# A change to a kernel

A Trainium2 kernel in raw Bass. Each change is traced through the code before it is run; then its result is given, and at the end why.

## The inputs

From the reference program:

~~~python
D_MODEL = 1024
BATCH = 1
SEQ = 256
DEPTH = 2
DEC_BATCH = 1
DEC_SEQ = 64
PAST_LEN = 512
CHUNK = 64
POOL_WINDOWS = (2, 4, 8, 16)
N_POOL_GROUPS = len(POOL_WINDOWS)
POOL_GW = D_MODEL // N_POOL_GROUPS
POOL_BUF = max(POOL_WINDOWS) - 1
WINDOW = 128
N_BACK = WINDOW // CHUNK
HEAD_DIM = 64
N_HEADS = D_MODEL // HEAD_DIM
N_KV_HEADS = 4
GROUP = N_HEADS // N_KV_HEADS
D_FF = 7 * D_MODEL // 2
N_EXPERTS = 8
TOP_K = 2
PLE_DIM = 256
EPS = 1e-6
N_A = DEPTH // 2
N_B = DEPTH - N_A
N_DENSE = (DEPTH + 1) // 2
N_MOE = DEPTH // 2
NEG = -1e30
kernel_name = 'yoco_pool_swa_sink_stream_step'
_drawn_inputs = setup_inputs
def setup_inputs(seed: int = 0) -> dict:
    key = jax.random.key(seed)
    ks = iter(jax.random.split(key, 40))
    f32 = jnp.float32
    def nrm(shape, scale=1.0):
        return jax.random.normal(next(ks), shape, f32) * scale
    kv_buf = _kv_buf_len()
    kvw = N_KV_HEADS * HEAD_DIM
    qw = N_HEADS * HEAD_DIM
    return {
        'x_prompt': nrm((BATCH, SEQ, D_MODEL)),
        'x_sample': nrm((DEC_BATCH, DEC_SEQ, D_MODEL)),
        'state_pool': nrm((N_A, DEC_BATCH, POOL_BUF, D_MODEL)),
        'cache_k': nrm((DEC_BATCH, kv_buf, N_KV_HEADS, HEAD_DIM)),
        'cache_v': nrm((DEC_BATCH, kv_buf, N_KV_HEADS, HEAD_DIM)),
        'p_prompt': nrm((DEPTH, BATCH, SEQ, PLE_DIM)),
        'p_sample': nrm((DEPTH, DEC_BATCH, DEC_SEQ, PLE_DIM)),
        'g_mix': 1.0 + nrm((DEPTH, D_MODEL), 0.05),
        'g_ffn': 1.0 + nrm((DEPTH, D_MODEL), 0.05),
        'g_ple': 1.0 + nrm((DEPTH, D_MODEL), 0.05),
        'g_kv': 1.0 + nrm((D_MODEL,), 0.05),
        'g_final': 1.0 + nrm((D_MODEL,), 0.05),
        'w_pool': nrm((N_A, N_POOL_GROUPS, POOL_GW, POOL_GW), POOL_GW ** -0.5),
        'pool_scale': 1.0 + nrm((N_A, D_MODEL), 0.1),
        'w_q': nrm((N_B, D_MODEL, qw), D_MODEL ** -0.5),
        'b_q': nrm((N_B, qw), 0.02),
        'w_k': nrm((D_MODEL, kvw), D_MODEL ** -0.5),
        'b_k': nrm((kvw,), 0.02),
        'w_v': nrm((D_MODEL, kvw), D_MODEL ** -0.5),
        'b_v': nrm((kvw,), 0.02),
        'w_o': nrm((N_B, qw, D_MODEL), qw ** -0.5),
        'sinks': nrm((N_B, N_HEADS), 0.5),
        'w1_dense': nrm((N_DENSE, D_MODEL, D_FF), D_MODEL ** -0.5),
        'w3_dense': nrm((N_DENSE, D_MODEL, D_FF), D_MODEL ** -0.5),
        'w2_dense': nrm((N_DENSE, D_FF, D_MODEL), D_FF ** -0.5),
        'w_router': nrm((N_MOE, D_MODEL, N_EXPERTS), D_MODEL ** -0.5),
        'b_router': nrm((N_MOE, N_EXPERTS), 0.01),
        'w1_moe': nrm((N_MOE, N_EXPERTS, D_MODEL, D_FF), D_MODEL ** -0.5),
        'w3_moe': nrm((N_MOE, N_EXPERTS, D_MODEL, D_FF), D_MODEL ** -0.5),
        'w2_moe': nrm((N_MOE, N_EXPERTS, D_FF, D_MODEL), D_FF ** -0.5),
        'w_ple_proj': nrm((DEPTH, PLE_DIM, D_MODEL), PLE_DIM ** -0.5),
        'w_ple_gate': nrm((DEPTH, D_MODEL, D_MODEL), D_MODEL ** -0.5),
    }
def setup_inputs(seed=0):
    import zlib
    import numpy as np
    out = dict(_drawn_inputs(seed))
    spreads = {}
    factors = {'g_ple': 2.957, 'b_q': 8.0, 'b_k': 3.053, 'sinks': 34.518, 'b_router': 4.858, 'b_v': 2.674}
    for name, (base, spread) in spreads.items():
        noise = np.random.default_rng([zlib.crc32(name.encode()), seed]).standard_normal(out[name].shape)
        drawn = base * np.exp(spread * noise) if base else spread * noise
        out[name] = __import__('jax').numpy.asarray(drawn.astype(out[name].dtype))
    for name, factor in factors.items():
        out[name] = (out[name] * factor).astype(out[name].dtype)
    return out
~~~

## The kernel

This version passes the check below. Parts that the changes do not touch are left out, as marked.

~~~python
import concourse.bass as bass
from concourse import mybir
from contextlib import ExitStack
F32 = mybir.dt.float32
F32R = mybir.dt.float32r
BF16 = mybir.dt.bfloat16
I32 = mybir.dt.int32
U32 = mybir.dt.uint32
ALU = mybir.AluOpType
ACT = mybir.ActivationFunctionType
AX = mybir.AxisListType
P = 128
D, TP, TS = 1024, 256, 64
T = TP + TS
KC = D // P
FF = 3584
FC = FF // P
NE = 8
HIST = 15
WINDOWS = (2, 4, 8, 16)
BAND = P + HIST
PLE = 256
NEG = -1e30
EPS = 1e-6
G_MIX0, G_FFN0, G_PLE0, G_KV, G_MIX1, G_FFN1, G_PLE1, G_FIN, POOL_SC, B_Q, B_K, B_V = range(12)
NVEC = 12
UNIT, NRAW, NSPL = 2048, 6, 3
Q_POOL = 0
Q_UP = 1
NUP = FF // 256
Q_DOWN = Q_UP + 2 * NUP
Q_PROJ = Q_DOWN + NUP
Q_GATE = Q_PROJ + 1
Q_K, Q_V = Q_GATE + 4, Q_GATE + 5
Q_Q = Q_V + 1
Q_O = Q_Q + 4
Q_EMB = Q_O + 4
Q_MOE = Q_EMB + 1
NBK = 7
SEQ = [("g", 0), ("u", 0)]
# ... lines 41 to 43 left out
NU = 2 * len(SEQ)
POS = {s: 2 * n for n, s in enumerate(SEQ)}
QBANK = (4, 6, 4, 6)
PVBANK = (7, 4)
ORDS = ((4, 5, 6, 7, 0, 1, 2, 3), (0, 1, 2, 3, 4, 5, 6, 7))
EBANK = (4, 5, 6, 0, 2, 3, 7, 5)
STATB = {1: 7, 2: 7, 3: 7, 4: 7, 5: 7, 6: 7}
assert POS["d", 0] == KC
NSLOT = NU // 2 + 3
NBACK = NU - 20
assert NU % NRAW == 0 and NU % NSPL == 0 and NRAW % NSPL == 0
RND = NU // NRAW
def build(nc, A):
    ctx = ExitStack()
    with ctx:
        def sb(name, shape, dt=F32):
            return ctx.enter_context(nc.sbuf_tensor("s_" + name, shape, dt))
        def sem(name):
            return ctx.enter_context(nc.semaphore(name))
        PS = ctx.enter_context(nc.psum_tensor("PS", [P, 8, 512], F32))
        raw = sb("raw", [P, NRAW, UNIT])
        Sh, Sl = sb("Sh", [P, NSPL, UNIT], F32R), sb("Sl", [P, NSPL, UNIT], F32R)
        NA = 12 * T
        Ah, Al = sb("Ah", [P, NA], F32R), sb("Al", [P, NA], F32R)
        G = sb("G", [P, FC * T])
        xT = sb("xT", [P, KC, T])
        hT = sb("hT", [P, KC, T])
# ... lines 71 to 83 left out
        wr = sb("wr", [P, KC, NE])
        br = sb("br", [P, NE])
        lgT = sb("lgT", [NE, T])
# ... lines 87 to 105 left out
        PT = sb("PT", [P, T], F32R)
# ... lines 107 to 109 left out
        y_dram = nc.dram_tensor("y_dram", (T + P, D), F32, kind="Internal").ap()
        rows_dram = nc.dram_tensor("rows_dram", (T, D), F32, kind="Internal").ap()
        cnt = sb("cnt", [1, 4])
        extra = sb("extra", [1, 1], I32)
        def view(t, a, n, k=None):
            v = t[:, a:a + n]
            return v if k is None else v.rearrange("p (k n) -> p k n", k=k)
        sq3 = view(sq, 0, KC * T, KC)
        Ah3, Al3 = view(Ah, 0, KC * T, KC), view(Al, 0, KC * T, KC)
        PA = (KC * T, 3072)
# ... lines 120 to 126 left out
        def operand(a, s, c):
            return view(a, KC * T + T * c, T) if s == 3 and c < 3 else view(a, T * c, T)
        guT = view(G, 0, FC * T, FC)
        GUOFF = [2 * T * n for n in (5, 0, 1, 2, 5, 0, 2, 5)]
        sig, gtm, ep3s = view(G, 0, 2 * T, 2), view(G, 2 * T, 2 * T, 2), (view(G, 4 * T, KC * T, KC), sq3)
        xw, yrows = view(G, 4 * T, KC * T, KC), view(G, 12 * T, 3 * D, 3)
        def squared(k):
            return sq3 if k < 5 else hT
        NKEY = TP + 128 + TS
# ... lines 136 to 163 left out
        sq_ready, stat_done, std_ready, x_ready = sem("sq_ready"), sem("stat_done"), sem("std_ready"), sem("x_ready")
        sum_ready, sgr_ready, gm_ready, gsc_ready, kvs_ready, qs_ready = (sem(n) for n in ("sum_ready", "sgr_ready", "gm_ready", "gsc_ready", "kvs_ready", "qs_ready"))
        h_ready, hh_ready, hl_ready = sem("h_ready"), sem("hh_ready"), sem("hl_ready")
# ... lines 167 to 173 left out
        lgT_done, lgT_ready = sem("lgT_done"), sem("lgT_ready")
# ... lines 175 to 190 left out
        def _(sp):
            def load(q, src, r=0):
                if q >= NRAW:
                    sp.wait_ge(lo_ready, r * NRAW + (q - NRAW + 1))
                if not isinstance(r, int):
                    sp.sem_inc(slots_freed, 1)
                sp.dma_start(raw[:, q % NRAW, :], src).then_inc(raw_loaded[q % NRAW], 16)
            def trunk(q):
                load(q, A["w_trunk"][q])
            def trunk_at(q, r):
                load(q, A["w_trunk"][bass.ds(r * NRAW + q, 1)].rearrange("a p n -> p (a n)"), r)
            def expert(e, n, r=0):
                load(Q_MOE + n, A["w_moe"][bass.ds(e * NU + n, 1)].rearrange("a p n -> p (a n)"), r)
# ... lines 204 to 217 left out
            sp.dma_start(sinks[:, :], A["sinks"]).then_inc(small_loaded, 16)
            sp.dma_start(wr[:, :, :], A["w_router"].rearrange("(k p) n -> p k n", p=P)).then_inc(small_loaded, 16)
            sp.dma_start(pT[:, :].rearrange("p (k t) -> p k t", k=2), A["pT"][0].rearrange("(k p) t -> p k t", p=P)).then_inc(p_loaded, 16)
            with sp.Fori(0, 3) as i:
# ... lines 222 to 244 left out
            for half in range(2):
                for t in range(3):
                    r = TS if t == 2 else P
                    o = 512 * half
                    sp.wait_ge(hrow_ready, 3 * half + t + 1)
                    sp.dma_start(rows_dram[P * t:P * t + r, o:o + 512], hrow[0:r, t, o:o + 512]).then_inc(rows_stored, 16)
            sp.wait_ge(xrow_loaded, 16)
# ... lines 252 to 276 left out
        NCONST = 13
# ... lines 278 to 284 left out
            def step(ins):
                steps[0] += 1
                ins.then_inc(built, 1)
                pool.wait_ge(built, steps[0])
# ... lines 289 to 332 left out
            def gather_rows(count):
                pool.wait_ge(ix_ready, count)
                pool.sem_inc(fetch_begun, 1)
                pool.indirect_dma_start(xrow, None, rows_dram, bass.IndirectOffsetOnAxis(ix[:, 0:1], 0)).then_inc(xrow_loaded, 16)
# ... lines 337 to 358 left out
        def _(act):
# ... lines 360 to 363 left out
            def hi(q, r=0):
                act.wait_ge(raw_loaded[q % NRAW], r * 16 + 16 * (q // NRAW + 1))
                if q >= NSPL:
                    act.wait_ge(unit_done, r * NRAW + (q - NSPL + 1))
                for o in (0, UNIT // 2):
                    nc.scalar.activation(Sh[:, q % NSPL, o:o + UNIT // 2], raw[:, q % NRAW, o:o + UNIT // 2], ACT.Copy).then_inc(hi_ready, 1)
            tables = [0]
            def table(f):
                tables[0] += 1
                nc.scalar.activation(spare[:, tables[0]:tables[0] + 1], eps[:, :], f)
            def squares(k, c0, c1):
                for c in range(c0, c1):
                    act.wait_ge(x_ready, KC * (k - 1) + c + 1)
                    nc.scalar.activation(squared(k)[:, c, :], xT[:, c, :], ACT.Square).then_inc(sq_ready, 1)
            def root(k):
                act.wait_ge(stat_done, k + 1)
                nc.scalar.activation(std[:, :], PS[:, STATB[k], 0:T], ACT.Sqrt, bias=eps[:, :], scale=1.0 / D).then_inc(std_ready, 1)
            def root_columns(k):
                act.wait_ge(stat_done, k + 1)
                nc.scalar.activation(stdc[:, 0:2], PS[:, STATB[k], 0:2], ACT.Sqrt, bias=eps[:, :], scale=1.0 / D)
                nc.scalar.activation(stdc[0:TS, 2:3], PS[0:TS, STATB[k], 2:3], ACT.Sqrt, bias=eps[0:TS, :], scale=1.0 / D).then_inc(std_ready, 1)
            def weighted(g, k, c0, c1):
                out = hT if k == 4 else xw
                for c in range(c0, c1):
                    act.wait_ge(x_ready, KC * (k - 1) + c + 1)
                    nc.scalar.activation(out[:, c, :], xT[:, c, :], ACT.Copy, scale=vec[:, g, c:c + 1]).then_inc(h_ready, 1)
            def high_g(s, g, k, c0=0, c1=KC):
                for c in range(c0, c1):
                    act.wait_ge(x_ready, KC * (k - 1) + (c | (k == 1)) + 1)
                    nc.scalar.activation(operand(Ah, s, c), xT[:, c, :], ACT.Copy, scale=vec[:, g, c:c + 1]).then_inc(hh_ready, 1)
            act.wait_ge(consts, 2)
            table(ACT.Sqrt)
            for t in range(3):
                r = TS if t == 2 else P
# ... lines 398 to 402 left out
            for c in range(KC):
                act.wait_ge(band_done, c + 1)
                nc.scalar.activation(Ah3[:, c, :], PS[:, c, 0:T], ACT.Copy).then_inc(hh_ready, 1)
            hi(1)
            hi(2)
# ... lines 408 to 412 left out
            def silu(r, b):
                act.wait_ge(gm_ready, r * 3 + (b + 1))
                act.wait_ge(gu_ready, r * 6 + (2 * b + 2))
                nc.scalar.activation(sg, gmt, ACT.Silu).then_inc(silu_done, 2)
            def high_gu(d, src):
                o = GUOFF[d]
                nc.scalar.activation(view(Ah, o, 2 * T), src, ACT.Copy).then_inc(gh_ready, 1)
            def six_units(i, j0=0):
                for j in range(j0, 6):
                    if j % 2 == 0:
                        silu(i, j // 2)
                    hi(Q_UP + j + NSPL, i)
# ... lines 425 to 444 left out
            hi(Q_PROJ + 1)
            table(ACT.Sqrt)
            act.wait_ge(p_loaded, 16)
            nc.scalar.activation(view(Ah, PA[0], 2 * T), pT[:, :], ACT.Copy).then_inc(ph_ready, 1)
            def embedding(layer, q, n):
                if n < KC - 1:
                    act.wait_ge(part_done, 7 * (15 + layer) + n + 1)
                else:
                    act.wait_ge(unit_done, q + 1)
                c = ORDS[layer][n]
                nc.scalar.activation(ep3s[layer][:, c, :], PS[:, EBANK[n] if layer else c, 0:T], ACT.Copy).then_inc(eple_ready, 1)
            def gate_phase(layer, k, s, g, q, r, ahead):
                for c in range(KC):
# ... lines 458 to 462 left out
                squares(k, 0, KC)
                table(ACT.Sqrt)
                if ahead:
                    hi(q + 3, r)
# ... lines 467 to 478 left out
                if layer:
                    for c in (KC - 2, KC - 1):
                        squares(k + 1, c, c + 1)
                        weighted(G_FIN, k + 1, c, c + 1)
                    table(ACT.Sqrt)
                    root_columns(k + 1)
                    act.wait_ge(rs_ready, 2)
                    for t in range(3):
                        r = TS if t == 2 else P
                        act.wait_ge(hrow_done, 7 + t)
                        nc.scalar.activation(yrows[0:r, t, 0:512], PS[0:r, t, :], ACT.Copy, scale=rsc[0:r, t:t + 1]).then_inc(yfirst_ready, 1)
            gate_phase(0, 2, 2, G_PLE0, Q_PROJ, 0, True)
            act.wait_ge(unit_done, Q_PROJ + 5)
            high_g(3, G_KV, 3, 3, KC)
            squares(3, 0, KC)
            table(ACT.Sqrt)
            hi(Q_GATE + 6)
            for c in range(KC):
# ... lines 497 to 506 left out
            for a in range(2):
                nc.scalar.activation(kTt[:, a, 0:TP], hT[:, a, 0:TP], ACT.Identity, bias=vec[:, B_K, a:a + 1])
                nc.scalar.activation(kTt[:, a, TP + 128:NKEY], hT[:, a, TP:T], ACT.Identity,
                                     bias=vec[:, B_K, a:a + 1]).then_inc(k_ready, 1)
            act.wait_ge(kvs_ready, 2)
            for a in range(2):
                nc.scalar.activation(vT[:, a, :], hT[:, 2 + a, :], ACT.Identity, bias=vec[:, B_V, a:a + 1]).then_inc(vT_ready, 1)
            hi(Q_V + 3)
            act.wait_ge(p_loaded, 32)
            nc.scalar.activation(view(Ah, PA[1], 2 * T), pT[:, :], ACT.Copy).then_inc(ph_ready, 1)
            def query(u):
                act.wait_ge(qs_ready, u + 1)
                for c in (2 * u, 2 * u + 1):
                    nc.scalar.activation(qT[:, c, :], hT[:, 4 + 2 * (u % 2) + c % 2, :], ACT.Identity, bias=vec[:, B_Q, c:c + 1]).then_inc(q_ready, 1)
                if u < 3:
                    hi(Q_Q + u + 3)
            def exps(j):
                b0, o = 2 * (j % 2), 25 * (j % 2)
                neg, acc = st[:, o + 5:o + 10], st[:, o + 15:o + 20]
                act.wait_ge(max_ready, j + 1)
                if j >= 2:
                    act.wait_ge(pT_done, 2 * j - 2)
                for h in range(2):
                    nc.scalar.activation(pp[:, b0 + h, 0:256], PS[:, b0 + h, 0:256], ACT.Exp, scale=0.125,
                                         bias=neg[:, h:h + 1], accum_out=acc[:, h:h + 1])
                    nc.scalar.activation(pp[:, b0 + h, 256:384], PS[:, b0 + h, 256:384], ACT.Exp, scale=0.125,
                                         bias=neg[:, 2 + h:3 + h], accum_out=acc[:, 2 + h:3 + h])
                nc.scalar.activation(psm[:, j % 2, 0:192].rearrange("p (b n) -> p b n", b=2), PS[:, b0:b0 + 2, 384:480], ACT.Exp,
                                     scale=0.125, bias=neg[:, 4:5], accum_out=acc[:, 4:5])
                nc.scalar.activation(st[:, o + 20:o + 25], st[:, o + 10:o + 15], ACT.Exp).then_inc(exp_done, 1)
            def high_o(j):
                act.wait_ge(pv_done, j + 1)
                nc.scalar.activation(Ah3[:, j, :], PS[:, PVBANK[j % 2], 0:T], ACT.Copy).then_inc(oh_ready, 1)
            table(ACT.Exp)
            query(0)
            query(1)
            query(2)
            exps(0)
            exps(1)
            query(3)
            for j in range(KC):
                if 1 <= j < KC - 1:
                    exps(j + 1)
                for n in range(2):
                    act.wait_ge(pT_done, 2 * j + n + 1)
                    nc.scalar.activation(pTr[:, 2 * (j % 2) + n, :], PS[:, 5 + n, :], ACT.Copy).then_inc(pT_ready, 1)
                if j:
                    high_o(j - 1)
            high_o(KC - 1)
            hi(Q_O + 2)
            table(ACT.Sqrt)
            hi(Q_O + 3)
            for u in range(4):
                for c in (2 * u, 2 * u + 1):
                    squares(4, c, c + 1)
                    weighted(G_FFN1, 4, c, c + 1)
                if u < 2:
                    hi(Q_O + u + 4)
            act.wait_ge(lgT_done, 1)
            nc.scalar.activation(lgT[:, :], PS[0:NE, 1, 0:T], ACT.Copy).then_inc(lgT_ready, 1)
            root_columns(4)
            act.wait_ge(rs_ready, 1)
            for n in range(6):
                half, t = n // 3, n % 3
                r = TS if t == 2 else P
                act.wait_ge(hrow_done, n + 1)
                nc.scalar.activation(hrow[0:r, t, 512 * half:512 * half + 512], PS[0:r, EBANK[n], :], ACT.Copy,
                                     scale=rsc[0:r, t:t + 1]).then_inc(hrow_ready, 1)
            table(ACT.Exp)
            act.wait_ge(top_ready, 1)
            nc.scalar.activation(rt[:, :, 1], rt[:, :, 0], ACT.Exp).then_inc(gexp_ready, 1)
            embedding(1, Q_EMB, 0)
            embedding(1, Q_EMB, 1)
            table(ACT.Silu)
            def high_x(hf, count):
                act.wait_ge(gath_done, count)
                nc.scalar.activation(view(Ah, 512 * hf, 512), PS[:, 1 + 3 * hf, :], ACT.Copy).then_inc(xh_ready, 1)
            hi(Q_O + 6)
            for n in range(2, KC):
                embedding(1, Q_EMB, n)
            high_x(0, 1)
            high_x(1, 2)
            hi(Q_O + 7)
            act.wait_ge(routed, 1)
            m = act.value_load(extra[0:1, 0:1], min_val=0, max_val=2)
            def turn(at, last):
                def high_t(b):
                    act.wait_ge(t_done, at(NBK) + (b + 1))
                    nc.scalar.activation(view(Ah, 1024 + 512 * (b % 2), 512), PS[:, 0, :], ACT.Copy).then_inc(th_ready, 1)
                for n in range(NU):
                    kind, b = SEQ[n // 2]
                    if n % 2 and kind == "g":
                        act.wait_ge(unit_done, at(NU) + (Q_MOE + n + 1))
                        nc.scalar.activation(sgm[:, b % 2, :], PS[:, 2 + 2 * (b % 2), :], ACT.Silu).then_inc(msilu_done, 1)
                    if n % 2 == 0 and kind == "u" and b:
                        high_t(b - 1)
                    if n == NU - 4:
                        if not last:
                            high_x(0, at(2) + 3)
                            high_x(1, at(2) + 4)
                        high_t(NBK - 1)
                    if n == NU - 1:
                        act.wait_ge(unit_done, at(NU) + (Q_MOE + NU))
                        act.wait_ge(gs_ready, at(1) + 1)
                        if not last:
                            act.wait_ge(y_summed, at(16) + 64)
                        for hf in range(2):
                            if last:
                                nc.scalar.activation(view(ysh, 512 * hf, 512), PS[:, 6 + hf, :], ACT.Copy, scale=gs[:, 0:1]).then_inc(yh_ready, 1)
                            else:
                                nc.scalar.activation(yrow[:, 512 * hf:512 * hf + 512], PS[:, 6 + hf, :], ACT.Copy,
                                                     scale=gs[:, 0:1]).then_inc(y_ready, 1)
                    hi(Q_MOE + n + NSPL, at(RND))
# ... lines 620 to 625 left out
        def _(pe):
            def mm(out, w, m, start, stop, **kw):
                return nc.tensor.matmul(out, w, m, start=start, stop=stop, **kw)
            def mm3(out, wh, wl, xh, xl, start, stop, **kw):
                mm(out, wh, xh, start, False, **kw)
                mm(out, wh, xl, False, False, **kw)
                return mm(out, wl, xh, False, stop, **kw)
            def unit(q, k, r=0):
                pe.wait_ge(lo_ready, r * NRAW + (q + 1))
                return (s[:, q % NSPL, :].rearrange("p (k n) -> p k n", k=k) for s in (Sh, Sl))
            def dense(out, wh, wl, c, xh, xl, ready=None):
                for k in range(KC):
                    if ready:
                        pe.wait_ge(ready[0], ready[1] + k + 1)
                    last = mm3(out, wh[:, k, P * c:P * c + P], wl[:, k, P * c:P * c + P], xh[:, k, :], xl[:, k, :], k == 0, k == KC - 1)
                return last
            def norm(k):
                pe.wait_ge(sum_ready, k)
                mm(PS[:, STATB[k], 0:T], ones[:, :], squared(k)[:, 0, :], True, True).then_inc(stat_done, 1)
            def norm_columns(k):
                pe.wait_ge(sum_ready, k)
                for t in range(3):
                    r = TS if t == 2 else P
                    last = mm(PS[0:r, STATB[k], t:t + 1], squared(k)[:, 0, P * t:P * t + r], ones[:, 0:1], True, True)
                last.then_inc(stat_done, 1)
            def banded(t, c):
                g, r = c // 2, TS + HIST if t == 2 else P
                o, n, w = ((0, BAND, first), (P, P, steady), (TP, TS, tail))[t]
                return mm(PS[:, c, o:o + n], hrows[0:r, t, P * c:P * c + P], w[0:r, g, 0:n], t == 0, t == 2, skip_group_check=True)
            pe.sem_inc(stat_done, 1)
            pe.wait_ge(hrows_ready, 1)
# ... lines 657 to 665 left out
            def pooled(g):
                wh, wl = unit(Q_POOL, KC)
                pe.wait_ge(hl_ready, 2 * g + 2)
                for c in (2 * g, 2 * g + 1):
                    o = P * (c % 2)
                    for i in (2 * g, 2 * g + 1):
                        last = mm3(PS[:, c, 0:T], wh[:, i, o:o + P], wl[:, i, o:o + P], Ah3[:, i, :], Al3[:, i, :], i == 2 * g, i == 2 * g + 1)
                    last.then_inc(unit_done if c == KC - 1 else part_done, 1)
# ... lines 674 to 694 left out
            def chunk_by_chunk(q, banks, s, left=None):
                w = [tuple(unit(q + n, KC)) for n in range(len(banks))]
                for k in range(KC):
                    pe.wait_ge(hl_ready, KC * s + k + 1)
                    for (wh, wl), bank in zip(w, banks):
                        for f in range(2):
                            last = mm3(PS[:, bank + f, 0:T], wh[:, k, P * f:P * f + P], wl[:, k, P * f:P * f + P], operand(Ah, s, k), operand(Al, s, k),
                                       k == 0, k == KC - 1, skip_group_check=True)
                    if left is not None and k < KC - 1:
                        last.then_inc(left, 1)
                last.then_inc(unit_done, len(banks))
            def first_units():
                w = [tuple(unit(Q_UP, KC))]
                def part(n, k):
                    for f in range(2):
                        last = mm3(PS[:, 2 * n + f, 0:T], w[n][0][:, k, P * f:P * f + P], w[n][1][:, k, P * f:P * f + P], Ah3[:, k, :], Al3[:, k, :],
                                   k == 0, k == KC - 1, skip_group_check=True)
                    return last
                pe.wait_ge(x_ready, 2)
                for k in range(4):
# ... lines 715 to 734 left out
            def down_unit(d, r=0):
                wh, wl = unit(Q_DOWN + d, 2, r)
                pe.wait_ge(gl_ready, r * 6 + (d + 1))
                o = GUOFF[d]
                gh, gl = view(Ah, o, 2 * T, 2), view(Al, o, 2 * T, 2)
                for c in range(KC):
                    if d == 0 and c == 4:
                        pe.wait_ge(gu_ready, 2 * NUP + 2)
                    for f in range(2):
                        last = mm3(PS[:, (c + 4) % 8, 0:T], wh[:, f, P * c:P * c + P], wl[:, f, P * c:P * c + P], gh[:, f, :], gl[:, f, :],
                                   d == 0 and f == 0, True, skip_group_check=True)
                    last.then_inc(unit_done if c == KC - 1 else part_done, 1)
            down_unit(0)
            down_unit(1)
            with pe.Fori(0, 2) as i:
                for d in range(2, 8):
                    down_unit(d, i)
            def embed(layer, q, ns):
                wh, wl = unit(q, 2)
                pe.wait_ge(pl_ready, layer + 1)
                pAh, pAl = (view(x, PA[layer], 2 * T, 2) for x in (Ah, Al))
                for n in ns:
                    c = ORDS[layer][n]
                    bank = EBANK[n] if layer else c
                    if not layer:
                        pe.wait_ge(x_ready, KC + n + 1)
                    elif n < 6:
                        pe.wait_ge(hrow_ready, n + 1)
                    elif n == 7:
                        pe.wait_ge(eple_ready, KC + 2)
                    for i in range(2):
                        last = mm3(PS[:, bank, 0:T], wh[:, i, P * c:P * c + P], wl[:, i, P * c:P * c + P], pAh[:, i, :], pAl[:, i, :], i == 0, i == 1)
                    last.then_inc(unit_done if n == KC - 1 else part_done, 1)
            def gate_phase(layer, k, s, q, r):
                order = ORDS[layer]
                if not layer:
                    embed(layer, q, range(KC))
                for u in range(4):
                    wh, wl = unit(q + 1 + u, KC, r)
# ... lines 774 to 782 left out
                if layer:
                    def turned(t, c, bank):
                        r = TS if t == 2 else P
                        return nc.tensor.transpose(PS[0:r, bank, P * (c % 4):P * (c % 4) + P], xw[:, c, P * t:P * t + r], ident[:, :])
                    pe.wait_ge(h_ready, KC + 4)
                    for t in range(3):
                        for c in range(4):
                            last = turned(t, c, t)
                        last.then_inc(hrow_done, 1)
                    pe.wait_ge(h_ready, KC + 7)
                    for t in range(3):
                        for c in range(4, 7):
                            turned(t, c, 3 + t)
                    pe.wait_ge(gsc_ready, KC * 2)
                    norm_columns(k + 1)
                    pe.wait_ge(h_ready, KC + 8)
                    for t in range(3):
                        turned(t, 7, 3 + t).then_inc(hrow_done, 1)
# ... lines 801 to 805 left out
            def scores(j):
                a, b0 = j // 4, 2 * (j % 2)
                def part(b, half, c0, cols, q0, keys):
                    o = 64 * b
                    return mm(PS[64 * half:64 * half + 64, b0 + b, c0:c0 + cols], qT[o:o + 64, j, q0:q0 + 64],
                              kTt[o:o + 64, a, keys:keys + cols], True, True, skip_group_check=True)
                def sample(b, half):
                    o = 64 * b
                    return mm(PS[o:o + 64, b0 + half, 384:480], qT[o:o + 64, j, TP:T],
                              kTt[o:o + 64, a, TP + 96 * half:TP + 96 * half + 96], True, True, skip_group_check=True)
                sample(0, 1)
                sample(1, 0).then_inc(crossed, 1)
# ... lines 818 to 848 left out
                        for a in range(2):
                            o = 256 * (t % 2) + P * a
                            last = nc.tensor.transpose(PS[0:n, t // 2, o:o + P], vT[:, a, P * t:P * t + n], ident[:, :])
                    last.then_inc(vt_done, 1)
            def transposed(j):
                for n in range(2):
                    pe.wait_ge(p_ready, 2 * j + n + 1)
                    if j == 0:
                        pe.wait_ge(qs_ready, n + 3)
                    if j:
                        pe.wait_ge(pT_ready, 2 * j + n - 1)
                    for blk in range(4):
                        src = psm[:, j % 2, P * n:P * n + P] if blk == 3 else pp[:, 2 * (j % 2) + n, P * blk:P * blk + P]
                        last = nc.tensor.transpose(PS[:, 5 + n, P * blk:P * blk + P], src, ident[:, :])
                    last.then_inc(pT_done, 1)
            def outputs(j):
                a = j // 4
                pe.wait_ge(pT_ready, 2 * j + 2)
                if j >= 2:
                    pe.wait_ge(ol_ready, j - 1)
                for step in range(5):
                    for b in range(2):
                        o, h, bank = 64 * b, 2 * (j % 2) + b, PVBANK[j % 2]
                        vc = slice(64 * (2 * a + b), 64 * (2 * a + b) + 64)
                        if step < 2:
                            mm(PS[o:o + 64, bank, P:2 * P], vv[:, step, vc], pTr[:, h, P * step:P * step + P], step == 0, step == 1, skip_group_check=True)
                        elif step == 2:
                            mm(PS[o:o + 64, bank, 0:P], vv[:, 0, vc], pTr[:, h, 2 * P:3 * P], True, True, skip_group_check=True)
                        elif step == 3:
                            mm(PS[o:o + 64, bank, TP:T], vv[:, 3, vc], pTr[:, 2 * (j % 2), 384 + o:384 + o + 64], True, False, skip_group_check=True)
                        else:
                            last = mm(PS[o:o + 64, bank, TP:T], vv[0:64, 2, vc], pTr[0:64, 2 * (j % 2) + 1, 384 + o:384 + o + 64], False, True, skip_group_check=True)
                last.then_inc(pv_done, 1)
            for j in range(KC):
                if j < KC - 2:
                    pe.wait_ge(q_ready, j + 3)
                    pe.wait_ge(exp_done, j + 1)
                    scores(j + 2)
                transposed(j)
                if j:
                    outputs(j - 1)
            outputs(KC - 1)
            def rows(half):
                for t in range(3):
                    r = TS if t == 2 else P
                    for q in range(4):
                        last = nc.tensor.transpose(PS[0:r, EBANK[3 * half + t], P * q:P * q + P], hT[:, 4 * half + q, P * t:P * t + r], ident[:, :])
                    last.then_inc(hrow_done, 1)
            for u in range(4):
                wh, wl = unit(Q_O + u, KC)
                if u >= 2:
                    pe.wait_ge(x_ready, 3 * KC + 2 * u - 2)
                for f in range(2):
                    dense(PS[:, 2 * (u % 2) + f, 0:T], wh, wl, f, Ah3, Al3, (ol_ready, 0)).then_inc(unit_done if f else half_done, 1)
            pe.wait_ge(h_ready, 4)
            rows(0)
            pe.wait_ge(small_loaded, 48)
            pe.wait_ge(h_ready, 6)
            for k in range(KC):
                if k >= 6:
                    pe.wait_ge(h_ready, k + 1)
                last = mm(PS[0:NE, 1, 0:T], wr[:, k, :], hT[:, k, :], k == 0, k == KC - 1)
            last.then_inc(lgT_done, 1)
            norm_columns(4)
            pe.wait_ge(lgT_ready, 1)
            for t in range(3):
                r = TS if t == 2 else P
                last = nc.tensor.transpose(PS[0:r, 1, NE * t:NE * t + NE], lgT[:, P * t:P * t + r], ident[0:NE, 0:NE])
            last.then_inc(lg_done, 1)
            rows(1)
            pe.wait_ge(sel_ready, 1)
            for t in range(4):
                for i in range(min(t, 2) + 1):
                    w = trib if i == t else onesb
                    last = mm(PS[:, 1, 8 * t:8 * t + 8], w[:, :], sel[:, i, :], i == 0, i == min(t, 2))
            last.then_inc(pos_done, 1)
            def gather(count):
                pe.wait_ge(xrow_loaded, count * 16)
                for hf in range(2):
                    for c in range(4):
                        last = nc.tensor.transpose(PS[:, 1 + 3 * hf, P * c:P * c + P], xrow[:, 512 * hf + P * c:512 * hf + P * c + P], ident[:, :])
                    last.then_inc(gath_done, 1)
            def slot_info():
                for t in range(3):
                    last = mm(PS[:, 1, 0:5], Pm[:, t, :], tg[:, t, :], t == 0, t == 2)
                last.then_inc(slots_done, 1)
            embed(1, Q_EMB, range(1))
            pe.wait_ge(number_ready, 1)
            for t in range(3):
                last = mm(PS[:, 1, 0:2], Pm[:, t, :], tg[:, t, 0:2], t == 0, t == 2)
            last.then_inc(number_done, 1)
            embed(1, Q_EMB, range(1, KC))
            pe.wait_ge(P_ready, 1)
            slot_info()
            pe.wait_ge(eple_ready, KC + 1)
            pe.wait_ge(sn_ready, 1)
            gather(1)
            pe.wait_ge(eple_ready, KC + 8)
            pe.wait_ge(routed, 1)
            m = pe.value_load(extra[0:1, 0:1], min_val=0, max_val=2)
            def turn(at, last):
                def up(kind, b, h):
                    n = POS[kind, b] + h
                    bank = 2 + 2 * (b % 2) + (kind == "u")
                    if kind == "g" and b == 0:
                        pe.wait_ge(xl_ready, at(2) + (h + 1))
                    if kind == "g" and b != 1 and h == 0:
                        pe.wait_ge(gum_ready, at(NBK) + (b + 1 if b == 0 else b))
                    wh, wl = unit(Q_MOE + n, 4, at(RND))
                    for k in range(4):
                        done = mm3(PS[:, bank, :], xgh[:, 4 * h + k, :], xgl[:, 4 * h + k, :], wh[:, k, :], wl[:, k, :],
                                   h == 0 and k == 0, h == 1 and k == 3)
                    done.then_inc(unit_done, 1)
                def transposes(b):
                    pe.wait_ge(gum_ready, at(NBK) + (b + 2))
                    pe.wait_ge(tl_ready, at(NBK) + (b + 1))
                    for q in range(4):
                        done = nc.tensor.transpose(PS[:, 0, P * q:P * q + P], gum[:, b % 2, P * q:P * q + P], ident[:, :])
                    done.then_inc(t_done, 1)
                def down(b, h):
                    if h == 0:
                        pe.wait_ge(tl_ready, at(NBK) + (b + 2))
                    if b == 0 and h == 0:
                        pe.wait_ge(y_ready, at(2) + 2)
                    wh, wl = unit(Q_MOE + POS["d", b] + h, 2, at(RND))
                    for f in range(2):
                        if POS["d", b] + h == NU - 4 and f == 1:
                            transposes(NBK - 1)
                        for hf in range(2):
                            j = 4 * (b % 2) + 2 * h + f
                            done = mm3(PS[:, 6 + hf, :], gth[:, j, :], gtl[:, j, :], wh[:, f, 512 * hf:512 * hf + 512], wl[:, f, 512 * hf:512 * hf + 512],
                                       b == 0 and h == 0 and f == 0, b == NBK - 1 and h == 1 and f == 1)
                    done.then_inc(unit_done, 1)
                def earlier(c):
                    if c == 0:
                        pe.wait_ge(y_back, 48)
                    else:
                        pe.wait_ge(y_added, c)
                    for t in range(3):
                        r = TS if t == 2 else P
                        done = nc.tensor.transpose(PS[:, 1, P * t:P * t + r], yback[0:r, t, P * c:P * c + P], ident[0:r, 0:r])
                    done.then_inc(yT_done, 1)
# ... lines 991 to 1013 left out
            for c in range(KC):
                if c == KC // 2:
                    pe.wait_ge(yl_ready, 2)
                o = slice(P * c, P * c + P)
                mm(PS[:, c, 0:T], ysh[:, o], PT[:, :], True, False)
                mm(PS[:, c, 0:T], ysl[:, o], PT[:, :], False, True).then_inc(scat_done, 1)
            gate_phase(1, 5, 5, Q_MOE + NU - 1, end)
        @block.vector
        def _(v):
            links = [0]
            def link(ins):
                links[0] += 1
                ins.then_inc(chain, 1)
                v.wait_ge(chain, links[0])
            def lo(q, r=0):
                for half in range(2):
                    v.wait_ge(hi_ready, r * (2 * NRAW) + (2 * q + half + 1))
                    o = half * (UNIT // 2)
                    last = nc.vector.tensor_tensor(Sl[:, q % NSPL, o:o + UNIT // 2], raw[:, q % NRAW, o:o + UNIT // 2],
                                                   Sh[:, q % NSPL, o:o + UNIT // 2].bitcast(F32), ALU.subtract)
                last.then_inc(lo_ready, 1)
            def low(out, x, high, done):
                return nc.vector.tensor_tensor(out, x, high.bitcast(F32), ALU.subtract).then_inc(done, 1)
            def norm(k):
                v.wait_ge(std_ready, k + 1)
                link(nc.vector.reciprocal(rstd[:, :], std[:, :]))
            def low_g(s, g, c):
                v.wait_ge(hh_ready, KC * s + c + 1)
                nc.vector.scalar_tensor_tensor(out=operand(Al, s, c), in0=xT[:, c, :], scalar=vec[:, g, c:c + 1], in1=operand(Ah, s, c).bitcast(F32),
                                               op0=ALU.mult, op1=ALU.subtract).then_inc(hl_ready, 1)
            def tree(k):
                v.wait_ge(sq_ready, KC * k + KC)
                q3 = squared(k)
                for n in (4, 2):
                    link(nc.vector.tensor_tensor(q3[:, 0:n, :], q3[:, 0:n, :], q3[:, n:2 * n, :], ALU.add))
                nc.vector.tensor_tensor(q3[:, 0, :], q3[:, 0, :], q3[:, 1, :], ALU.add).then_inc(sum_ready, 1)
            def added(k, c):
                v.wait_ge(sq_ready, KC * k + c + 1)
                ins = nc.vector.tensor_tensor(squared(k)[:, 0, :], squared(k)[:, 0, :], squared(k)[:, c, :], ALU.add)
                if c < KC - 1:
                    link(ins)
                else:
                    ins.then_inc(sum_ready, 1)
# ... lines 1057 to 1064 left out
            def band(g, w):
                v.wait_ge(built, 4 * g + 4)
                nc.vector.tensor_copy(first[:, g, w - 1:BAND], steady[:, g, w - 1:BAND])
                nc.vector.tensor_copy(first[:, g, 0:w - 1], head[:, 0:w - 1])
                nc.vector.tensor_copy(tail[0:TS, g, :], steady[0:TS, g, 0:TS])
                nc.vector.tensor_copy(tail[TS:TS + HIST, g, :], steady[TS:TS + HIST, g, BAND - TS:BAND]).then_inc(bands, 1)
            def normed(t):
                r = TS if t == 2 else P
                v.wait_ge(std3_ready, t + 1)
                link(nc.vector.reciprocal(rs[0:r, t:t + 1], std3[0:r, t:t + 1]))
                v.wait_ge(g_loaded, 16)
                nc.vector.scalar_tensor_tensor(out=hrows[0:r, t, :], in0=xrows[0:r, t, :], scalar=rs[0:r, t:t + 1], in1=gB[0:r, :],
                                               op0=ALU.mult, op1=ALU.mult).then_inc(hrows_ready, 1)
# ... lines 1078 to 1110 left out
            def glu_dense(r, b, out):
                bank = 6 if isinstance(r, int) and r == 0 and b == 1 else 2
                v.wait_ge(silu_done, r * 6 + (2 * b + 4))
                nc.vector.tensor_tensor(sg, sg, rstd2, ALU.mult).then_inc(sgr_ready, 1)
                v.wait_ge(sgr_ready, r * 3 + (b + 1))
                v.wait_ge(unit_done, r * 6 + (Q_UP + 2 * b + 2))
                nc.vector.tensor_tensor(out, sg, PS[:, bank:bank + 2, 0:T], ALU.mult).then_inc(gu_ready, 2)
            def gate_scaled(r, b):
                bank = 4 if isinstance(r, int) and r == 0 and b == 1 else 0
                v.wait_ge(silu_done, r * 6 + (2 * b + 2))
                v.wait_ge(unit_done, r * 6 + (Q_UP + 2 * b + 1))
                nc.vector.tensor_tensor(gmt, PS[:, bank:bank + 2, 0:T], rstd2, ALU.mult).then_inc(gm_ready, 1)
            def six_units(i, at, j0=0):
                for j in range(j0, 6):
                    if j % 2:
                        glu_dense(i, j // 2, at(j // 2))
                    else:
                        gate_scaled(i, j // 2)
                    lo(Q_UP + j + NSPL, i)
# ... lines 1130 to 1134 left out
            def low_gu(d, src):
                low(view(Al, GUOFF[d], 2 * T), src, view(Ah, GUOFF[d], 2 * T), gl_ready)
# ... lines 1137 to 1201 left out
            for a in range(2):
                nc.vector.tensor_tensor(hT[:, 2 * a:2 * a + 2, :], PS[:, 2 * a:2 * a + 2, 0:T], rstd2, ALU.mult).then_inc(kvs_ready, 1)
            lo(Q_K + 3)
            def low_p1():
                v.wait_ge(ph_ready, 2)
                low(view(Al, PA[1], 2 * T), pT[:, :], view(Ah, PA[1], 2 * T), pl_ready)
            def query_scaled(u):
                if u >= 2:
                    v.wait_ge(q_ready, 2 * u - 2)
                v.wait_ge(unit_done, Q_Q + u + 1)
                nc.vector.tensor_tensor(hT[:, 4 + 2 * (u % 2):6 + 2 * (u % 2), :], PS[:, QBANK[u]:QBANK[u] + 2, 0:T], rstd2,
                                        ALU.mult).then_inc(qs_ready, 1)
            query_scaled(0)
# ... lines 1215 to 1232 left out
            def maxima(j):
                b0, o = 2 * (j % 2), 25 * (j % 2)
                mx, neg, ds_ = (st[:, o + 5 * i:o + 5 * i + 5] for i in range(3))
                v.wait_ge(score_done, j + 1)
                nc.vector.reduce_max(mx[:, 0:2], PS[:, b0:b0 + 2, 0:256], AX.X)
                nc.vector.reduce_max(mx[:, 2:4], PS[:, b0:b0 + 2, 256:384], AX.X)
                link(nc.vector.reduce_max(mx[:, 4:5], PS[:, b0:b0 + 2, 384:480], AX.XY))
                link(nc.vector.scalar_tensor_tensor(out=mx, in0=mx, scalar=0.125, in1=sinks[:, 5 * j:5 * j + 5], op0=ALU.mult, op1=ALU.max))
                nc.vector.tensor_scalar(neg, mx, -1.0, None, ALU.mult)
                nc.vector.tensor_tensor(ds_, sinks[:, 5 * j:5 * j + 5], mx, ALU.subtract).then_inc(max_ready, 1)
            def probabilities(j):
                b0, o = 2 * (j % 2), 25 * (j % 2)
                acc, es = st[:, o + 15:o + 20], st[:, o + 20:o + 25]
                v.wait_ge(exp_done, j + 1)
                link(nc.vector.tensor_tensor(acc, acc, es, ALU.add))
                link(nc.vector.reciprocal(acc, acc))
                nc.vector.tensor_scalar(psm[:, j % 2, 0:192], psm[:, j % 2, 0:192], acc[:, 4:5], None, ALU.mult)
                for h in range(2):
                    nc.vector.tensor_scalar(pp[:, b0 + h, 0:256], pp[:, b0 + h, 0:256], acc[:, h:h + 1], None, ALU.mult)
                    nc.vector.tensor_scalar(pp[:, b0 + h, 256:384], pp[:, b0 + h, 256:384], acc[:, 2 + h:3 + h], None, ALU.mult).then_inc(p_ready, 1)
            def low_o(j):
                v.wait_ge(oh_ready, j + 1)
                low(Al3[:, j, :], PS[:, PVBANK[j % 2], 0:T], Ah3[:, j, :], ol_ready)
# ... lines 1256 to 1300 left out
            def column(c):
                return rt[:, :, c:c + 1].broadcast_to([P, 3, NE])
# ... lines 1303 to 1311 left out
            def one_hots(e, steps):
                v.wait_ge(stepped, steps)
                for t in range(3):
                    nc.vector.tensor_scalar(Pm[:, t, :], iota[:, 0:P], posm[:, t, bass.ds(e, 1)], None, ALU.is_equal)
                nc.vector.tensor_copy(tg[:, :, 2:5], gpart[:, :, bass.ds(e, 1), :]).then_inc(P_ready, 1)
                v.wait_ge(P_ready, steps)
                nc.vector.tensor_scalar(posm[:, :, bass.ds(e, 1)], posm[:, :, bass.ds(e, 1)], float(-P), None, ALU.add).then_inc(stepped, 1)
            def low_x(hf, count):
                v.wait_ge(xh_ready, count)
                low(view(Al, 512 * hf, 512), PS[:, 1 + 3 * hf, :], view(Ah, 512 * hf, 512), xl_ready)
            def take_slots(count):
                v.wait_ge(slots_done, count)
                nc.vector.reduce_sum(sn[:, 0:1], PS[:, 1, 0:2], AX.X)
                nc.vector.reduce_sum(sn[:, 1:2], PS[:, 1, 2:5], AX.X).then_inc(sn_ready, 1)
                v.wait_ge(sn_ready, count)
                nc.vector.tensor_scalar(ix[:, :], sn[:, 0:1], float(T), float(T - 1), ALU.add, ALU.min).then_inc(ix_ready, 1)
            def place_slots(count):
                nc.vector.scalar_tensor_tensor(out=empty[:, :], in0=sn[:, 0:1], scalar=0.0, in1=slot[:, :],
                                               op0=ALU.is_ge, op1=ALU.mult).then_inc(empty_ready, 1)
                v.wait_ge(empty_ready, count)
                nc.vector.scalar_tensor_tensor(out=ixn[:, :], in0=sn[:, 0:1], scalar=float(T), in1=empty[:, :],
                                               op0=ALU.add, op1=ALU.add).then_inc(ixn_ready, 1)
            def use_gates(count):
                nc.vector.tensor_copy(gs[:, :], sn[:, 1:2]).then_inc(gs_ready, 1)
# ... lines 1336 to 1370 left out
                def low_t(b):
                    v.wait_ge(th_ready, at(NBK) + (b + 1))
                    o = 1024 + 512 * (b % 2)
                    low(view(Al, o, 512), PS[:, 0, :], view(Ah, o, 512), tl_ready)
# ... lines 1375 to 1438 left out
def kernel(**inputs):
# ... lines 1440 to 1443 left out
    def chunks(x):
        return x.reshape(KC, P).T
# ... lines 1446 to 1455 left out
    for j in range(8):
        for b in range(2):
            sink[:, 5 * j + b] = sink[:, 5 * j + 2 + b] = sk[heads[2 * j + b]]
            sink[64 * b:64 * b + 64, 5 * j + 4] = sk[heads[2 * j + b]]
    def rows(w, n):
        return w.reshape(n, -1, P, w.shape[1]).transpose(0, 2, 1, 3).reshape(n, P, UNIT)
    def columns(w, u):
        return rows(w[:, 256 * u:256 * u + 256], 1)
# ... lines 1464 to 1498 left out
    for name, x in ins.items():
        arrays["in_" + name] = np.ascontiguousarray(x)
        A[name] = nc.dram_tensor("in_" + name, x.shape, mybir.dt.from_np(x.dtype), kind="ExternalInput").ap()
    for name, shape in outs.items():
        A[name] = nc.dram_tensor("out_" + name, shape, F32, kind="ExternalOutput").ap()
# ... lines 1504 to 1507 left out
    def keys(x):
        return np.ascontiguousarray(x.reshape(4, 64, 128).transpose(2, 0, 1))[None]
# ... lines 1510 to 1513 left out
~~~

## The check

Each version is built for the chip and then run in the instruction-level simulator with its race detector on. The run must end, and the outputs must be finite and agree with the reference within bounds. A version can fail by a data race, a semaphore race, a deadlock, NaN or inf, wrong values, a read of memory that it has not written, or a refusal by the build. The simulator fills memory that was never written with NaN and refuses most reads of bytes that still belong to an earlier tile. The race detector takes semaphore waits and drains, with what follows from them, as order. Queue order serves between TensorE's matmuls and transposes, except in the row-tile case below; on another engine it does not order a compute instruction's write after an earlier compute instruction's read, whatever the distance. It also counts as data races, when nothing orders them, two engines on one PSUM bank and 32-partition quadrant, reads included; two matmuls from different row tiles of one tiling mode into one bank and quadrant; and two Pool instructions in which different Q7 cores both read or both write the same 16 partitions, the cores being counted from each operand's start partition. A wait on an engine's compute instruction covers its earlier compute instructions. Most reads of SBUF or PSUM bytes last written under another tensor's name are refused, padding included.

## Change 1, to the kernel above

~~~diff
--- before.py
+++ after.py
@@ -562,17 +562,18 @@
                     weighted(G_FFN1, 4, c, c + 1)
                 if u < 2:
                     hi(Q_O + u + 4)
-            act.wait_ge(lgT_done, 1)
-            nc.scalar.activation(lgT[:, :], PS[0:NE, 1, 0:T], ACT.Copy).then_inc(lgT_ready, 1)
             root_columns(4)
             act.wait_ge(rs_ready, 1)
             for n in range(6):
                 half, t = n // 3, n % 3
                 r = TS if t == 2 else P
+                if n == 3:
+                    table(ACT.Exp)
+                    act.wait_ge(lgT_done, 1)
+                    nc.scalar.activation(lgT[:, :], PS[0:NE, 1, 0:T], ACT.Copy).then_inc(lgT_ready, 1)
                 act.wait_ge(hrow_done, n + 1)
                 nc.scalar.activation(hrow[0:r, t, 512 * half:512 * half + 512], PS[0:r, EBANK[n], :], ACT.Copy,
                                      scale=rsc[0:r, t:t + 1]).then_inc(hrow_ready, 1)
-            table(ACT.Exp)
             act.wait_ge(top_ready, 1)
             nc.scalar.activation(rt[:, :, 1], rt[:, :, 0], ACT.Exp).then_inc(gexp_ready, 1)
             embedding(1, Q_EMB, 0)
@@ -888,8 +889,8 @@
                 if j:
                     outputs(j - 1)
             outputs(KC - 1)
-            def rows(half):
-                for t in range(3):
+            def rows(half, blocks=(0, 1, 2)):
+                for t in blocks:
                     r = TS if t == 2 else P
                     for q in range(4):
                         last = nc.tensor.transpose(PS[0:r, EBANK[3 * half + t], P * q:P * q + P], hT[:, 4 * half + q, P * t:P * t + r], ident[:, :])
@@ -904,24 +905,29 @@
             rows(0)
             pe.wait_ge(small_loaded, 48)
             pe.wait_ge(h_ready, 6)
-            for k in range(KC):
-                if k >= 6:
-                    pe.wait_ge(h_ready, k + 1)
-                last = mm(PS[0:NE, 1, 0:T], wr[:, k, :], hT[:, k, :], k == 0, k == KC - 1)
+            def logits(k):
+                return mm(PS[0:NE, 1, 0:T], wr[:, k, :], hT[:, k, :], k == 0, k == KC - 1)
+            logits(0)
+            norm_columns(4)
+            for k in range(1, KC):
+                pe.wait_ge(h_ready, k + 1)
+                last = logits(k)
             last.then_inc(lgT_done, 1)
-            norm_columns(4)
+            rows(1, (0,))
             pe.wait_ge(lgT_ready, 1)
             for t in range(3):
                 r = TS if t == 2 else P
                 last = nc.tensor.transpose(PS[0:r, 1, NE * t:NE * t + NE], lgT[:, P * t:P * t + r], ident[0:NE, 0:NE])
             last.then_inc(lg_done, 1)
-            rows(1)
+            rows(1, (1, 2))
+            embed(1, Q_EMB, range(1))
             pe.wait_ge(sel_ready, 1)
             for t in range(4):
                 for i in range(min(t, 2) + 1):
                     w = trib if i == t else onesb
                     last = mm(PS[:, 1, 8 * t:8 * t + 8], w[:, :], sel[:, i, :], i == 0, i == min(t, 2))
             last.then_inc(pos_done, 1)
+            embed(1, Q_EMB, range(1, 2))
             def gather(count):
                 pe.wait_ge(xrow_loaded, count * 16)
                 for hf in range(2):
@@ -932,12 +938,11 @@
                 for t in range(3):
                     last = mm(PS[:, 1, 0:5], Pm[:, t, :], tg[:, t, :], t == 0, t == 2)
                 last.then_inc(slots_done, 1)
-            embed(1, Q_EMB, range(1))
             pe.wait_ge(number_ready, 1)
             for t in range(3):
                 last = mm(PS[:, 1, 0:2], Pm[:, t, :], tg[:, t, 0:2], t == 0, t == 2)
             last.then_inc(number_done, 1)
-            embed(1, Q_EMB, range(1, KC))
+            embed(1, Q_EMB, range(2, KC))
             pe.wait_ge(P_ready, 1)
             slot_info()
             pe.wait_ge(eple_ready, KC + 1)
~~~

### Trace

1. Hunks in order.
   - ScalarE: the `lgT` copy (bank 1, `lgT_done`/`lgT_ready`) moves from before `root_columns(4)` to the `n == 3` trip of the hrow loop. `table(ACT.Exp)` moves there too.
   - TensorE: `rows` gains `blocks`.
   - TensorE: the logits loop is split. `norm_columns(4)` (bank 7, `sum_ready`, `stat_done`) now sits after `logits(0)`. `rows(1,(0,))` (bank 0) comes before the `lgT_ready` wait, and `rows(1,(1,2))` (banks 2, 3) after `lg_done`.
   - TensorE: `embed(1, Q_EMB, range(1))` (bank 4) moves before the `sel_ready` wait, and n = 1 (bank 5) goes right after `pos_done`. The remainder is `range(2, KC)`.

2. Logits loop. Before `logits(0)` the queue has `pe.wait_ge(h_ready, 6)`. The loop then waits for h_ready 2, 3, ..., 8. Values up to 6 are already met, and k = 6 and 7 wait for 7 and 8 as before. The start flag is on k = 0 and stop on k = 7, and each is still issued once. Every hT chunk is written by `weighted(G_FFN1, 4, ...)` before its own increment. `last` is logits(7), so `lgT_done` still covers all eight.

3. Does `norm_columns(4)` in the middle of the open group destroy the partial sum? It writes `PS[0:r, 7, t:t+1]` with start True, while logits go to bank 1. The Trainium skill's PSUM page gives the zero region as one 2 KiB bank by the quadrants written, so clearing bank 7 leaves bank 1's bits alone. Might a group check object, since there is no `skip_group_check`? `down` in `turn` interleaves open groups in banks 6 and 7, also without that flag, and places `transposes(NBK - 1)` in bank 0 between them. An open group in another bank is therefore accepted there.

4. Is bank 7 free at the earlier point? Its earlier user is `PVBANK[0] = 7` for even j, read by `high_o` and `low_o`. The `dense` calls on Q_O wait `(ol_ready, 0)` up to 8, and `low_o` waits `oh_ready`, so both readers are done. The operand `squared(4)[:, 0]` is guarded by `sum_ready` 4. That sum needs the squares of all eight chunks. ScalarE issues those in the u loop, ahead of any wait on this TensorE stretch. The products they need come from Q_O units issued earlier. The new place adds no cycle through printed lines.

5. ScalarE order is now `root_columns(4)` (stat_done 5), `rs_ready` 1, hrow 0, 1, 2, then `lgT_done`, the copy and hrow 3, 4, 5. On TensorE, `norm_columns(4)` precedes all waits on `lgT_ready`, so stat_done arrives. `hrow_done` reaches 3 from `rows(0)`, 4 from `rows(1,(0,))`, and 5 and 6 from `rows(1,(1,2))`.
   - Trips n = 0..2 need 1..3, which are already given.
   - At n = 3 the copy needs `lgT_done`, issued before `rows(1,(0,))`, and then hrow_done 4, which needs no `lgT_ready`.
   - Trips 4 and 5 need counts that follow the `lgT_ready` wait, and the copy has by then been issued.
   The chain runs through without a circle.

6. Does VectorE produce `rs_ready` before waiting on `lg_done`? ScalarE now needs `rs_ready` before it makes `lgT_ready`. If VectorE waited for `lg_done` first, this would be a deadlock. The VectorE lines for that stretch are left out, so this question cannot be settled. `stdc`, its only evident source, is available earlier now. Nothing printed shows the harmful order.

7. Bank conflicts around `rows`. `rows(1,(0,))` writes bank 0, last used by Q_O unit 2. The residual add read it before x_ready for chunks 4 and 5, and h_ready 8 lies behind that. Banks 2 and 3 (unit 3, chunks 6 and 7) are likewise covered by h_ready 8, through the x_ready wait in `weighted`. While ScalarE reads bank 1 for `lgT`, TensorE writes only bank 0 and then stops at `lgT_ready`. After `lg_done`, TensorE writes banks 2, 3 and 4, while a VectorE read of the logits would be in bank 1. The next bank 1 write waits `sel_ready`, as before.

8. Transposes of `lgT` use 8 rows into bank 1, after full-height matmuls there. The full-height writes have `lgT_done`, then the ScalarE copy, then `lgT_ready` behind them, so completion is ordered by semaphores. The row-block transposes in between use bank 0.

9. `embed(1, ..., range(1))` waits `lo_ready` Q_EMB+1, `pl_ready` 2 and `hrow_ready` 1. `hrow_ready` 1 means ScalarE has finished bank 4. ScalarE's part of the weights is `hi(Q_O + u + 4)` at u = 0, with Q_EMB = Q_O + 4. It needs unit_done Q_O+2, which unit 1 gives. VectorE's `lo(Q_EMB)` and the call of `low_p1` are in left-out lines. If either followed a wait on `pos_done`, TensorE would now stop for ever. Before the change, n = 0 was the first thing after `pos_done`, so the printed lines allow either place. The hi being issued during the Q_O loop points to an early lo, but does not prove it.

10. `embed` n = 1 waits `hrow_ready` 2, so bank 5 has been read. It lies between `pos_done` and the `number_ready` wait, and uses bank 5 while positions are read from bank 1. In the remainder, n = 2..5 wait hrow_ready 3..6. n = 6 writes bank 7, whose reader `root_columns(4)` precedes the hrow copies that n = 5 already waited for. n = 7 writes bank 5 and waits eple_ready KC+2, given by `embedding(1, Q_EMB, 1)`. That call needs part_done 7·16+2, which n = 1 supplies before n = 7 is reached.

11. Counts of `part_done` and `unit_done`: each n is still issued once and in order, with seven part increments and one unit increment at n = 7. The three `range` pieces are 0, 1 and 2..7. ScalarE reaches `embedding(1, Q_EMB, 0)` after `top_ready`. That rests on `lg_done`, and TensorE issues this before the first embed.

12. ScalarE writes ep3s[1], which is sq3. Its old readers are the sums in `added` and `norm_columns(4)`. The first has `sum_ready` 4 behind it and the second `stat_done` 5, waited in `root_columns(4)` ahead of the writes. No race arises.

13. `table(ACT.Exp)` keeps its ordinal, so its column of `spare` is unchanged. Only Copy activations follow it before the real Exp. The skill's ScalarE page puts copy in every table set, so the values hold.

14. Weighing: the printed lines give consistent counts, free banks and no cycle. The riskiest new access is embed n = 0 into bank 4 ahead of `sel_ready`, closed by `pe.wait_ge(hrow_ready, n + 1)`. The remaining risk is a deadlock through VectorE's unseen order of `rs_ready` or `lo(Q_EMB)`. The forecast is that the version passes.

Verdict before the run: it passes the check (chance of passing: 85 in 100).

### Result

The version passed the check.

## Why change 1 passed

A near version failed with a data race:

~~~text
RaceCondition: Single-core race (core 0)
READ(s_hT) without proper synchronization with prior op WRITE(s_hT) which is Activation instruction #349, but this READ is only synchronized with Activation instructions through #348.
Prior Instruction I-1819 : ACT Activation wait:S[x_ready]>=32 out=[dt.float32@s_hT_set+2240:[[2560, 128], [1, 320]]] in=[dt.float32@s_xT_set+2240:[[2560, 128], [1, 320]], 0, dt.float32@s_vec_set+47:[[96, 128], [1, 1]], 0] func=ActivationFunctionType.Copy  update:S[h_ready]++1
[cut]
~~~

From that version to this one:

~~~diff
--- before.py
+++ after.py
@@ -911,4 +911,5 @@
             norm_columns(4)
             for k in range(1, KC):
+                pe.wait_ge(h_ready, k + 1)
                 last = logits(k)
             last.then_inc(lgT_done, 1)
~~~

The place most easily broken is the split logits loop. `logits(k)` reads `hT[:, k, :]`, and the explicit wait before `logits(0)` is only `pe.wait_ge(h_ready, 6)`, which covers chunks 0 to 5. The loop's `pe.wait_ge(h_ready, k + 1)` supplies 7 and 8 for chunks 6 and 7.

The near version lacks that line. The blamed write starts at element 2240 = 7·320, which is chunk 7, written by `weighted(G_FFN1, 4, c, c + 1)` with `update:S[h_ready]++1`. "Only synchronized with Activation instructions through #348" fits the code. `norm_columns(4)` waits `sum_ready` 4, which rests on all eight squares. ScalarE issues each chunk's square just before its `weighted`, so the last square is likely #348. It covers chunk 6's write, but not #349.

The reader is likely `logits(7)`; the message does not name it. The wait at k = 7 also covers `rows(1, (0,))`, which reads chunks 4 to 7 and has no h wait of its own.

The deciding rule is the check's: a wait on an engine's compute instruction covers its earlier compute instructions, never a later one. The `norm_columns(4)` move is safe beside the open logits group, because it clears bits in bank 7 and the logits are in bank 1 (the Trainium skill's PSUM page).

On a chip. No chip run of this version is shown, and a pass in the simulator leaves that open.

The trace in hindsight. The forecast was right. Step 2 decided it: it ran the waits to h_ready 8 and saw that chunks 6 and 7 need 7 and 8. Step 7 rests on the same h_ready 8. 

Steps 6 and 9 left doubts on unprinted VectorE lines: whether `rs_ready` comes before a wait on `lg_done`, and whether `lo(Q_EMB)` and `low_p1` come before a wait on `pos_done`. The run ended, so neither order deadlocks. Step 3's doubt about a group check is also settled. Step 14 named embed n = 0 into bank 4 as the riskiest access; the near version shows that the read of hT chunk 7 was at least as exposed.

To carry over. When a consumer loop is split around another wait, recount for each chunk which producer increment is covered. A wait that reaches the last square does not cover the weighted copy that ScalarE issues just after it.
